# A change to a kernel

A Trainium2 kernel in raw Bass. Each change is traced through the code before it is run; then its result is given, and at the end why.

## The inputs

From the reference program:

~~~python
D_MODEL = 1024
BATCH = 1
SEQ = 1024
DEPTH = 1
CTX_LEN = 256
GRID_W = 64
D_MIX = D_MODEL
D_LRU = D_MIX // 2
LRU_BLOCKS = 8
LRU_BLOCK_W = D_LRU // LRU_BLOCKS
CONV_W = 4
LRU_C = 8.0
GLA_HEADS = 4
D_GLA_V = D_MIX - D_LRU
D_GLA_K = D_GLA_V // 2
GLA_DK = D_GLA_K // GLA_HEADS
GLA_DV = D_GLA_V // GLA_HEADS
GATE_RANK = 16
GATE_TAU = 16.0
GLA_CHUNK = 64
N_EXPERTS = 32
TOP_K = 4
D_EXPERT = D_MODEL
SWIGLU_LIMIT = 7.0
SWIGLU_ALPHA = 1.702
MOE_BLOCK = 128
N_MOD = 6
DEEPNORM_ALPHA = (2.0 * DEPTH) ** 0.25
DEEPNORM_BETA = (8.0 * DEPTH) ** -0.25
LN_EPS = 1e-5
RMS_EPS = 1e-6
SPLIT_SIZES = (D_LRU, D_LRU, D_GLA_K, D_GLA_K, D_GLA_V, D_GLA_V, GATE_RANK)
D_IN = sum(SPLIT_SIZES)
SPLIT_POINTS = tuple(sum(SPLIT_SIZES[:i + 1]) for i in range(len(SPLIT_SIZES) - 1))
kernel_name = "hymba_rglru_gla_moe_dit_layer"
f32 = jnp.float32
~~~

The reference program's inputs, by name, type and shape:

~~~text
x: float32 [1, 1024, 1024]
c: float32 [1, 1024]
ctx: float32 [1, 256, 1024]
c_ctx: float32 [1024]
w_ada: float32 [1, 1024, 6144]
b_ada: float32 [1, 6144]
w_in: float32 [1, 1024, 2576]
conv_w: float32 [1, 4, 512]
conv_b: float32 [1, 512]
lru_wa: float32 [1, 2, 8, 64, 64]
lru_ba: float32 [1, 2, 512]
lru_wx: float32 [1, 2, 8, 64, 64]
lru_bx: float32 [1, 2, 512]
lru_lam: float32 [1, 2, 512]
gla_wa: float32 [1, 2, 16, 256]
gla_ba: float32 [1, 2, 256]
gla_norm_g: float32 [1, 512]
w_out: float32 [1, 1024, 1024]
ln1_g: float32 [1, 1024]
ln1_b: float32 [1, 1024]
w_router: float32 [1, 1024, 32]
b_router: float32 [1, 32]
w_gate: float32 [1, 32, 1024, 1024]
b_gate: float32 [1, 32, 1024]
w_up: float32 [1, 32, 1024, 1024]
b_up: float32 [1, 32, 1024]
w_down: float32 [1, 32, 1024, 1024]
b_down: float32 [1, 32, 1024]
ln2_g: float32 [1, 1024]
ln2_b: float32 [1, 1024]
~~~

## The kernel

This version passes the check below. Parts that the changes do not touch are left out, as marked.

~~~python
import math
from contextlib import ExitStack
import concourse.bass as bass
from concourse import mybir
ALU = mybir.AluOpType
ACT = mybir.ActivationFunctionType
AX_X = mybir.AxisListType.X
F32 = mybir.dt.float32
I32 = mybir.dt.int32
U32 = mybir.dt.uint32
P = 128
BANK = 512
ds = bass.ds
class Chain:
    def __init__(self, eng, sem):
        self.eng, self.sem, self.n = eng, sem, 0
    def link(self, ins):
        self.n += 1
        ins.then_inc(self.sem, 1)
        self.eng.wait_ge(self.sem, self.n)
def layer(nc, x, c, ctx, c_ctx, w_ada, b_ada, w_in, conv_w, conv_b, lru_wa, lru_ba, lru_wx, lru_bx,
          lru_lam, gla_wa, gla_ba, gla_norm_g, w_out, ln1_g, ln1_b, w_router, b_router, w_gate,
          b_gate, w_up, b_up, w_down, b_down, ln2_g, ln2_b, out):
    SEQ, D = x.shape[1], x.shape[2]
    CTX = ctx.shape[1]
    L = SEQ + CTX
    GRID_W = 64
    ROWS = SEQ // GRID_W
    KD = D // P
    NT, NTC = SEQ // P, CTX // P
    D_LRU = conv_w.shape[2]
    JL = D_LRU // P
    DK, DV = 64, 128
    HEADS = (D - D_LRU) // DV
    PAIRS = HEADS // 2
    RANK = gla_wa.shape[2]
    CH = 64
    NCH, NCHC = SEQ // CH, CTX // CH
    NE, TOPK = w_router.shape[2], 4
    ALPHA = 2.0 ** 0.25
    LN_EPS, RMS_EPS = 1e-5, 1e-6
    LIMIT, SWIGLU = 7.0, 1.702
    HT, QR = 64, 32
    QW = D // 4
    MAXJ = NE - 1 + SEQ * TOPK // P
    OUTER, INNER = 16, 4
    assert OUTER * INNER >= MAXJ + 1
    JOBS = OUTER * INNER
    JW = JOBS + 4
    GUP, DNP = 8, 4
    NC = 8
    J_TYP, J_ORD, J_E, J_FIRST, J_LIVE, J_NJ, J_STORED, J_THREE = range(8)
    TROWS = OUTER * INNER + 4
    NOTOKEN = 1 << 20
    segs_all = [(0, 512), (512, 1024), (1024, L)]
    segs_lat = segs_all[:2]
    h2_dram = nc.dram_tensor("h2_rows", [SEQ, D], F32).ap()
    acc_dram = nc.dram_tensor("stream_rows", [SEQ, D], F32).ap()
    tab_dram = nc.dram_tensor("job_table", [P, NC], I32).ap()
    ctxs = ExitStack()
    with ctxs:
        def sb(name, shape, dt=F32):
            return ctxs.enter_context(nc.sbuf_tensor(name, shape, dt))
        def sem(name):
            return ctxs.enter_context(nc.semaphore(name))
# ... lines 66 to 76 left out
        tab = sb("tab", [1, NC * TROWS], I32)
        C_C, C_CTX, C_BADA, C_CONVW, C_CONVB = 0, 8, 16, 32, 48
        C_BA, C_BX, C_LAM, C_GBA, C_GN, NPAR = 52, 60, 68, 76, 80, 84
        AW = 45056
        arena = sb("arena", [P, AW])
        def reg(off, *shape):
            n = 1
            for s in shape:
                n *= s
            assert off + n <= AW
            v = arena[:, off:off + n]
            if len(shape) == 2:
                v = v.rearrange("p (a b) -> p a b", a=shape[0])
            if len(shape) == 3:
                v = v.rearrange("p (a b c) -> p a b c", a=shape[0], b=shape[1])
            if len(shape) == 4:
                v = v.rearrange("p (a b c d) -> p a b c d", a=shape[0], b=shape[1], c=shape[2])
            return v
        O_YT, O_XL, O_QT, O_KT, O_V, O_AL, O_U, O_L, O_W, O_Z = (
            0, 8192, 13312, 15360, 17920, 23040, 24320, 34560, 39680, 42752)
        YT = reg(O_YT, KD, SEQ)
        XL = reg(O_XL, JL, L)
        QT = reg(O_QT, PAIRS, SEQ)
        KT = reg(O_KT, PAIRS, L)
        V = reg(O_V, NT + NTC, HEADS * DV)
        AL = reg(O_AL, L)
        wada1 = [reg(off, 2, 4 * BANK) for off in (0, 4096, O_U, O_U + 4096)]
        AS = 2 * P
# ... lines 105 to 111 left out
        WRING = 3
# ... lines 113 to 122 left out
        NSLOT = 2 + NCH
# ... lines 124 to 138 left out
        O_RT = o
        o = O_X1 + 18432
        OH = reg(o, NT, TOPK, NE); o += 1024
# ... lines 142 to 146 left out
        ixf = reg(o, NT, 8); o += 64
        ev = reg(o, NT, TOPK); o += 32
        iot = reg(o, NE); o += 32
        assert o <= AW
        o = 18432
        tmpO = reg(o, NT, TOPK, NE); o += 1024
        Gx = reg(o, NT, NE); o += 256
        rt = reg(o, 16, NE); o += 512
        pos, posi = reg(o, NT, TOPK), reg(o + 32, NT, TOPK).bitcast(I32); o += 64
        slotf, jobf = reg(o, NT, TOPK), reg(o + 32, NT, TOPK); o += 64
        loi, hii = reg(o, NT, TOPK).bitcast(I32), reg(o + 32, NT, TOPK).bitcast(I32); o += 64
        empty = reg(o, 4, JOBS); o += 4 * JOBS
        over = reg(o, NT, NE); o += 256
# ... lines 160 to 166 left out
        assert o <= 24576
        slot_is = reg(O_X1, NT, TOPK, P)
        job_is = reg(O_X1 + 4096, NT, TOPK, JOBS, 2)
        lw = lruw[:, :, :].rearrange("p a b -> p (a b)")
        topw = lw[:, 512:544].rearrange("p (t k) -> p t k", t=NT)
# ... lines 172 to 184 left out
        CW = D // 4
# ... lines 186 to 189 left out
        tabc = small[:, 32:32 + NC].bitcast(I32)
        st, mv = small[:, 0:12], small[:, 12:14]
        ln_sum, ln_neg, ln_sq, ln_std, ln_r = (small[:, c:c + NT] for c in (16, 24, 40, 48, 56))
        fmask = reg(AW - P, P)
        eps_ln, eps_rms = sb("eps_ln", [P, 1]), sb("eps_rms", [P, 1])
        csil = sb("csil", [P, KD, 2])
        wa_sb = sb("wa_sb", [P, 2, 2 * P])
        decay = sb("decay", [P, 2, 2, NCH + NCHC])
        ssq, rr = par[:, C_BADA:C_BADA + 2 * NT], par[:, C_C:C_C + 2 * NT]
        ring = [reg(2048 * q, 2, D) for q in range(GUP + DNP)]
        o = O_X1 + 8192
        xg = reg(o, D); o += 1024
        xT = reg(o, KD, P); o += 1024
        gb = reg(o, D); o += 1024
        ub = reg(o, D); o += 1024
        sg = reg(o, D); o += 1024
        aT = reg(o, KD, P); o += 1024
        yb = reg(o, D); o += 1024
        ebias = reg(o, 3, D); o += 3072
        assert o <= AW
        xacc = reg(16384, 2, D)
        brow = adarow[0:1, 0:3, :].rearrange("p a b -> p (a b)")
        mod2 = ada1[:, :, :, :].rearrange("p a b c -> p (a b c)")[:, 0:2 * KD].rearrange("p (s k) -> p s k", s=2)
        fin = reg(0, NT, D)
        ln2r = reg(8192, 2, D)
        lnx = reg(10240, 2, D)
        EARLY = 4
        last_is = reg(O_X1 + 4096, EARLY, P)
        last_tok = lw[:, 620:621]
        psall = ctxs.enter_context(nc.psum_tensor("psall", [P, 8 * BANK], F32))
        ps = [psall[:, i * BANK:(i + 1) * BANK] for i in range(8)]
        psG, psU = psall[:, 0:2 * BANK], psall[:, 2 * BANK:4 * BANK]
        psT, psY = psall[:, 4 * BANK:6 * BANK], psall[:, 6 * BANK:8 * BANK]
        FULL = [(0, P, 0, 0, D)]
        HALF = [(HT * j, HT * j + HT, 0, BANK * j, BANK) for j in range(2)]
        QUARTER = [(QR * j, QR * j + QR, BANK, QW * j, QW) for j in range(4)]
        JOB_KINDS = {4: (FULL, 0, D), 3: (HALF + QUARTER, 0, BANK + QW), 2: (HALF, 0, BANK), 1: (QUARTER, BANK, BANK + QW)}
        QUARTER_AT = {1: 0, 3: HT}
        settled = sem("settled")
        var_ready, std_ready = sem("var_ready"), sem("std_ready")
        vch, ach, pch = sem("vector_chain"), sem("scalar_chain"), sem("pool_chain")
        const_ready = sem("const_ready")
        d_par, d_lruw, d_bada, d_wv = sem("d_par"), sem("d_lruw"), sem("d_bada"), sem("d_wv")
        d_wada = [sem(f"d_wada{i}") for i in range(4)]
        d_adaw, ada2_mm, arow1_out, arow1_ready, ada_summed = (
            sem("d_adaw"), sem("ada2_mm"), sem("arow1_out"), sem("arow1_ready"), sem("ada_summed"))
        d_x = [sem(f"d_x{i}") for i in range(3)]
        d_win = [sem(f"d_win{i}") for i in range(WRING)]
        par_turned, par_ready, cs_ready = sem("par_turned"), sem("par_ready"), sem("cs_ready")
        ada_used, ada1_ready, adarow_done = sem("ada_used"), sem("ada1_ready"), sem("adarow_done")
        x_turned, uT_act, uT_dve = sem("x_turned"), sem("uT_act"), sem("uT_dve")
        proj_done, proj_act, proj_dve, conv_started = sem("proj_done"), sem("proj_act"), sem("proj_dve"), sem("conv_started")
        lru_mm, lru_sig, lru_exp, lru_b2, lru_sqrt, lru_ix, lru_done, cl_ready = (
            sem("lru_mm"), sem("lru_sig"), sem("lru_exp"), sem("lru_b2"), sem("lru_sqrt"), sem("lru_ix"),
            sem("lru_done"), sem("cl_ready"))
# ... lines 245 to 260 left out
        x_scaled, x_stored = sem("x_scaled"), [sem("x_stored0"), sem("x_stored1")]
        iota_ready, top_exp_in, top_exp, tab_stored, tab_ready = (
            sem("iota_ready"), sem("top_exp_in"), sem("top_exp"), sem("tab_stored"), sem("tab_ready"))
        tab_col, moe_clear, mod_turned = sem("tab_col"), sem("moe_clear"), sem("mod_turned")
        y_biased, w_now = sem("y_biased"), sem("w_now")
        d_gu = [sem(f"d_gu{q}") for q in range(GUP)]
        d_dn = [sem(f"d_dn{q}") for q in range(DNP)]
# ... lines 268 to 275 left out
        d_fin = [sem(f"d_fin{t}") for t in range(NT)]
        d_ln2, ln2_scaled, fin_ready, fin_stored = (
            sem("d_ln2"), sem("ln2_scaled"), sem("fin_ready"), sem("fin_stored"))
        row_mid, row_sq = sem("row_mid"), sem("row_sq")
        JB = 5
        CQ, CK, CV = 2 * D_LRU, 2 * D_LRU + PAIRS * P, 2 * D_LRU + 2 * PAIRS * P
        CG = CV + HEADS * DV
        CA = CG + HEADS * DV
# ... lines 284 to 289 left out
        tiles += [("g", j, CG + j * P, P) for j in range(HEADS)]
        for n, (kind, j, c0, w) in enumerate(tiles):
            if n == JL:
                jobs += [("v", T, None, None) for T in range(NT + NTC)]
# ... lines 294 to 300 left out
        NPA, NPV = counts
# ... lines 302 to 317 left out
        def arena_rev(ap, n):
            return ap[:, n - 1::-1]
        def uT_in(n):
            v = ps[4 + n % 4]
            return v[:, :].rearrange("p (r w) -> p r w", w=GRID_W) if n < 16 else v[:, 0:CTX]
        def uT_out(n):
            return colmajor(uT[:, n % 8, 0:SEQ], 8 * (n // 8), 8) if n < 16 else uT[:, n % 8, SEQ:L]
        def grid_half(ap, seg):
            w0, w1 = seg[0] // ROWS, seg[1] // ROWS
            return ap.rearrange("p (r w) -> p w r", w=GRID_W)[:, w0:w1, :]
        def grid_cols(ap, w0, w1):
            return ap.rearrange("p (r w) -> p w r", w=GRID_W)[:, w0:w1, :]
        def half(ap):
            return ap[:, :].rearrange("p (w r) -> p w r", r=ROWS)
        def colmajor(ap, r0, nr):
            return ap.rearrange("p (w r) -> p r w", r=ROWS)[:, r0:r0 + nr, :]
        order = [[NCH + i for i in range(NCHC)] + list(range(NCH)),
                 [NCH + NCHC - 1 - i for i in range(NCHC)] + list(range(NCH))[::-1]]
        def slot(n):
            return n % 2 if n < NCHC else 2 + n - NCHC
        NS = NCHC + NCH
        def settle(eng):
            eng.sem_inc(settled, 1)
        KEY_GROUPS = [(0, [(0, t) for t in range(4)]), (1, [(0, t) for t in range(4, 8)]),
                      (2, [(0, 8), (0, 9), (1, 8), (1, 9)]), (3, [(1, t) for t in range(4)]),
                      (0, [(1, t) for t in range(4, 8)])]
        STATE_GROUPS = [list(range(8)), list(range(8, 16)), list(range(16, NS - 1))]
        def state_at(pr, g, d, n):
            before_ = 2 * sum(len(m) for m in STATE_GROUPS[:g]) + d * len(STATE_GROUPS[g])
            return 2 * pr * (NS - 1) + before_ + STATE_GROUPS[g].index(n) + 1
        def chunked(ap):
            return ap.rearrange("p (a b i) -> p b a i", a=4, b=KD)
        def natural(ap):
            return ap.rearrange("p (b a i) -> p b a i", a=4, b=KD)
        def o_at(T, h):
            return ps[4 + 2 * h + T // 4][:, (T % 4) * P:(T % 4 + 1) * P]
        def total(T):
            return psall[:, 2 * T * BANK:(2 * T + 2) * BANK] if T < EARLY else fin[:, T]
        block = ctxs.enter_context(nc.Block())
        @block.sync
        def _(sp):
            def rows(src, n):
                return src.rearrange("(a b) -> a b", b=P) if n else src
            at = [0]
            def param(ap, n):
                sp.dma_start(prow[at[0]:at[0] + n, :], ap).then_inc(d_par, 16)
                at[0] += n
# ... lines 365 to 381 left out
            def proj_tile(n):
                _, _, c0, w = tiles[n]
                if n >= WRING:
                    sp.wait_ge(proj_done, last_tile[n - WRING] + 1)
                sp.dma_start(wring[n % WRING][:, :, 0:w], win_v[:, :, c0:c0 + w]).then_inc(d_win[n % WRING], 16)
            def ada_piece(i):
                if i:
                    sp.wait_ge(ada_summed, i)
                c0 = 2 * D + i * AS
                sp.dma_start(wada2, wada_v[:, :, c0:c0 + AS]).then_inc(d_adaw, 16)
# ... lines 392 to 424 left out
            def gu_pieces(e, u):
                for q in range(GUP):
                    if u is not None:
                        sp.wait_ge(gu_used, GUP * u + (q + 1))
                    w_v = (w_gate, w_up)[q % 2][0].rearrange("e (q c p) n -> e q p c n", c=2, p=P)[:, q // 2]
                    sp.dma_start(ring[q], w_v[ds(e, 1)].rearrange("a p c n -> p (a c) n")).then_inc(d_gu[q], 16)
# ... lines 431 to 447 left out
            sp.wait_ge(tab_stored, 16)
            sp.dma_start(tab[0:1, :], tab_dram[0:TROWS].rearrange("a b -> (a b)").unsqueeze(0)).then_inc(tab_ready, 16)
            sp.wait_ge(tab_ready, 16)
            def dn_pieces(e, u):
                for q in range(DNP):
                    sp.wait_ge(dn_used, DNP * u + (q + 1))
                    w_v = w_down[0].rearrange("e (q c p) n -> e q p c n", c=2, p=P)[:, q]
                    sp.dma_start(ring[GUP + q], w_v[ds(e, 1)].rearrange("a p c n -> p (a c) n")).then_inc(d_dn[q], 16)
            def bias_rows(e):
                for g, b_v in enumerate((b_gate, b_up)):
                    sp.dma_start(brow[:, g * D:(g + 1) * D], b_v[0][ds(e, 1)]).then_inc(d_bias, 16)
            def down_row(e):
                sp.dma_start(brow[:, 2 * D:3 * D], b_down[0][ds(e, 1)]).then_inc(d_bdn, 16)
# ... lines 461 to 464 left out
            with sp.Fori(0, OUTER) as o4:
                live = sp.value_load(tab[0:1, ds(o4 * (INNER * NC) + J_LIVE, 1)], min_val=0, max_val=1)
                with sp.If(live > 0):
                    with sp.Fori(0, INNER) as i4:
                        u = o4 * INNER + i4
                        nxt = sp.value_load(tab[0:1, ds(u * NC + (2 * NC + J_FIRST), 1)], min_val=0, max_val=1)
                        with sp.If(nxt > 0):
                            e = sp.value_load(tab[0:1, ds(u * NC + (2 * NC + J_E), 1)], min_val=0, max_val=NE - 1)
                            spread = sp.value_load(tab[0:1, ds(u * NC + (NC + J_ORD), 1)], min_val=16, max_val=16 * NE)
                            sp.wait_ge(bias_spread, spread)
                            settle(sp)
                            bias_rows(e)
                            gu_pieces(e, u)
                        now = sp.value_load(tab[0:1, ds(u * NC + (NC + J_FIRST), 1)], min_val=0, max_val=1)
                        with sp.If(now > 0):
                            ed = sp.value_load(tab[0:1, ds(u * NC + (NC + J_E), 1)], min_val=0, max_val=NE - 1)
                            with sp.If(u > 0):
                                spread = sp.value_load(tab[0:1, ds(u * NC + J_ORD, 1)], min_val=16, max_val=16 * NE)
                                sp.wait_ge(bdn_spread, spread)
                                settle(sp)
                            down_row(ed)
                            dn_pieces(ed, u)
                        sp.nop()
                    sp.nop()
            njobs = sp.value_load(tab[0:1, J_NJ:J_NJ + 1], min_val=SEQ * TOPK // P, max_val=MAXJ)
            others = sp.value_load(tab[0:1, ds(njobs * NC + J_STORED, 1)], min_val=16, max_val=16 * P)
            sp.wait_ge(gu_used, njobs * GUP)
            settle(sp)
            for i, v in enumerate((ln2_g, ln2_b)):
                sp.dma_start(ln2r[:, i], v.partition_broadcast(P).rearrange("p a n -> p (a n)")).then_inc(d_ln2, 16)
            sp.wait_ge(y_stored, others)
            settle(sp)
            for t in range(EARLY):
                sp.dma_start(fin[:, t], acc_dram[t * P:(t + 1) * P, :]).then_inc(d_fin[t], 16)
            sp.wait_ge(y_stored, njobs * 16)
            settle(sp)
            for t in range(EARLY, NT):
                sp.dma_start(fin[:, t], acc_dram[t * P:(t + 1) * P, :]).then_inc(d_fin[t], 16)
            for t in range(NT):
                sp.wait_ge(fin_ready, t + 1)
                sp.dma_start(out[0, t * P:(t + 1) * P, :], fin[:, t]).then_inc(fin_stored, 16)
            sp.wait_ge(fin_stored, 16 * NT)
        def gate_up(pe, kind, u, order_, k0, k1):
            if k0 == 0:
                pe.wait_ge(xT_ready, u + 1)
                pe.wait_ge(gu_free, u + 1)
            sweeps = {4: ("full",), 3: ("half", "quarter"), 2: ("half",), 1: ("quarter",)}[kind]
            for sweep in sweeps:
                for k in range(k0, k1):
                    for g in range(2):
                        q = 2 * (k // 2) + g
                        if k % 2 == 0 and sweep == sweeps[0]:
                            pe.wait_ge(d_gu[q], order_)
                            if kind < 4:
                                settle(pe)
                        w = ring[q][:, k % 2]
                        if sweep == "full":
                            for s in range(2):
                                mm = pe.matmul(ps[2 * g + s], xT[:, k, :], w[:, s * BANK:(s + 1) * BANK],
                                               start=(k == 0), stop=(k == KD - 1))
                        if sweep == "half":
                            for j in range(2):
                                mm = pe.matmul(ps[2 * g][HT * j:HT * j + HT, :], xT[:, k, 0:HT], w[:, j * BANK:(j + 1) * BANK],
                                               start=(k == 0), stop=(k == KD - 1), skip_group_check=True)
                        if sweep == "quarter":
                            r = slice(QUARTER_AT[kind], QUARTER_AT[kind] + QR)
                            for j in range(4):
                                mm = pe.matmul(ps[2 * g + 1][QR * j:QR * j + QR, 0:QW], xT[:, k, r], w[:, j * QW:(j + 1) * QW],
                                               start=(k == 0), stop=(k == KD - 1), skip_group_check=True)
                        if k % 2 and sweep == sweeps[-1]:
                            mm.then_inc(gu_used, 1)
        def down(pe, kind, u, order_):
# ... lines 537 to 540 left out
            for sweep in sweeps:
                for k in range(KD):
                    if k % 2 == 0 and sweep == sweeps[0]:
                        pe.wait_ge(d_dn[k // 2], order_)
                        if kind < 4:
                            settle(pe)
                    w = ring[GUP + k // 2][:, k % 2]
                    if sweep == "full":
# ... lines 549 to 576 left out
        def job_row(eng, regs, row):
            eng.reg_load(regs, tab[0:1, ds(row * NC, len(regs))])
        def typ_of(eng, reg):
            return eng.snap(reg, min_val=0, max_val=4)
        def ord_of(eng, reg, bounded):
            eng.reg_alu(bounded, reg, 16, ALU.max)
            return eng.snap(bounded, min_val=16, max_val=16 * NE)
        def turn(pe, src, n, first=0):
            for k in range(first, n):
                mm = pe.transpose(psT[:, k * P:(k + 1) * P], src[:, k * P:(k + 1) * P], ident[:, :])
            return mm
# ... lines 588 to 600 left out
            def turn_ada():
                pe.wait_ge(arow1_ready, 4)
                for q in range(2 * KD):
                    j, m = q // 4, q % 4
                    r = slice(32 * j, 32 * j + 2)
                    mm = pe.transpose(ps[j][:, 2 * m:2 * m + 2], arow1[r, m * P:(m + 1) * P], ident[r, r])
                mm.then_inc(arow1_out, 1)
# ... lines 608 to 684 left out
            def turn_keys(pr):
                pe.wait_ge(qk_decayed, 4 * pr + 4)
                for g, (bank, group) in enumerate(KEY_GROUPS):
                    if g == 4:
                        pe.wait_ge(ke_ready, 5 * pr + 1)
                    for c, (d, t) in enumerate(group):
                        mm = pe.transpose(ps[bank][:, c * P:(c + 1) * P], gLA[:, d, t * P:(t + 1) * P], ident[:, :])
                    mm.then_inc(ke_turned, 1)
# ... lines 693 to 705 left out
            def scores(pr, T):
                if T >= 2:
                    pe.wait_ge(sc_ready, 2 * (NT * pr + T - 1))
                for d in range(2):
                    for h in range(2):
                        mm = pe.matmul(ps[2 * (T % 2) + h][:, d * P:(d + 1) * P],
                                       gK[pr][64 * h:64 * h + 64, d, T * P:(T + 1) * P],
                                       gQ[pr][64 * h:64 * h + 64, d, T * P:(T + 1) * P], start=True, stop=True)
                mm.then_inc(sc_mm, 1)
# ... lines 715 to 730 left out
            def mix(pr):
                pe.wait_ge(s_ready, 2 * (pr + 1) * (NS - 1))
                scores(pr, 0)
                for T in range(NT):
                    if T + 1 < NT:
                        scores(pr, T + 1)
                    outputs(pr, T)
            def turn_outputs(pr):
                for T in range(NT):
                    pe.wait_ge(on_act, NT * pr + 4 * (T // 4) + 4)
                    if pr:
                        pe.wait_ge(on_dve, 4 * (T // 4) + 4)
                    for h in range(2):
                        mm = pe.transpose(o_at(T, h), gN[:, T, h, :], ident[:, :])
                    mm.then_inc(on_turned, 1)
# ... lines 746 to 763 left out
            def ranks(T):
                pe.wait_ge(sel_ready, T + 1)
                if T:
                    pe.matmul(ps[7][:, T * NE:(T + 1) * NE], ones[:, :], Mc[:, T - 1, :], start=True, stop=False,
                              skip_group_check=True)
                pe.matmul(ps[7][:, T * NE:(T + 1) * NE], tri[:, :], Mx[:, T, :], start=(T == 0), stop=True,
                          skip_group_check=True).then_inc(rank_mm, 1)
            def out_lru(t):
                if t >= 2:
                    pe.wait_ge(y_gated, 2 * (t - 1))
                for s in range(2):
                    for k in range(JL):
                        pe.matmul(ps[2 * (t % 2) + s][:, :], YT[:, k, t * P:(t + 1) * P],
                                  wout[:, k, s * BANK:(s + 1) * BANK], start=(k == 0), stop=False)
            def out_gla(t):
                for s in range(2):
                    for k in range(JL, KD):
                        mm = pe.matmul(ps[2 * (t % 2) + s][:, :], YT[:, k, t * P:(t + 1) * P],
                                       wout[:, k, s * BANK:(s + 1) * BANK], start=False, stop=(k == KD - 1))
                    mm.then_inc(out_mm, 1)
            def turn_rows(T):
                pe.wait_ge(x1_ready, T + 1)
                if T >= 1:
                    pe.wait_ge(h2T_ready, 2 * T)
                for k in range(KD):
                    mm = pe.transpose(ps[4 + k // 4][:, (k % 4) * P:(k % 4 + 1) * P],
                                      X1[:, T, k * P:(k + 1) * P], ident[:, :])
                    if k % 4 == 3:
                        mm.then_inc(h2_turned, 1)
            def first_rows(T):
                pe.wait_ge(list_in, T + 1)
                pe.matmul(ps[0][:, 0:TOPK], first_is[:, T, :], id1[:, T, :], start=(T == 0), stop=(T == NT - 1),
                          skip_group_check=True).then_inc(list_mm, 1)
            def logits(T):
                if T == 0:
                    pe.wait_ge(d_rt, 32)
                pe.wait_ge(h2T_ready, 2 * T + 2)
                if T >= 1:
                    pe.wait_ge(sel_ready, T)
                for k in range(KD):
                    mm = pe.matmul(ps[6][:, 0:NE], h2T[:, k, :], wrt[:, k, :],
                                   start=(k == 0), stop=(k == KD - 1))
                mm.then_inc(logit_mm, 1)
                if T >= 1:
                    ranks(T - 1)
# ... lines 809 to 890 left out
            def sum_rows(T, w, rows, first):
                for h in range(2):
                    mm = pe.matmul(ps[2 * T + h], w, rows[:, h * BANK:(h + 1) * BANK], start=first, stop=not first)
                return mm
# ... lines 895 to 904 left out
        def _(act):
# ... lines 906 to 920 left out
            def logit_size(pr, d):
                n = 3 * (2 * pr + d)
                if pr:
                    act.wait_ge(qk_decayed, 4 * pr)
                gbias = par[:, C_GBA + d * PAIRS + pr:C_GBA + d * PAIRS + pr + 1]
                for b, (s0, s1) in enumerate(segs_all):
                    act.wait_ge(z_min, n + b + 1)
                    act.activation(gBC[d][:, s0:s1], ps[JB + b][:, 0:s1 - s0], ACT.Abs, bias=gbias).then_inc(z_abs, 1)
            def log_term(pr, d):
                n = 2 * pr + d
                act.wait_ge(z_abs, 3 * n + 3)
                act.activation(gBC[d], gBC[d], ACT.Exp, scale=-1.0).then_inc(z_log, 1)
                act.wait_ge(z_log, 2 * n + 1)
                act.activation(gBC[d], gBC[d], ACT.Ln, bias=1.0).then_inc(z_log, 1)
            def decays(pr, d):
                n = 2 * pr + d
                act.wait_ge(cum_step, 8 if pr else 2 * n + 2)
                act.activation(gQ[pr][:, d], gBC[d][:, 0:SEQ], ACT.Exp, scale=1.0 / 16).then_inc(eq_act, 1)
                act.activation(gK[pr][:, d], gBC[d][:, 0:SEQ], ACT.Exp, scale=-1.0 / 16).then_inc(eq_act, 1)
                act.wait_ge(ends_in, 2 * n + 2)
                act.activation(gLA[:, d], gLA[:, d], ACT.Exp, scale=1.0 / 16).then_inc(ends_exp, 1)
                act.activation(decay[:, pr, d], decay[:, pr, d], ACT.Exp, scale=1.0 / 16).then_inc(ends_exp, 1)
# ... lines 943 to 1001 left out
            def keys_out(pr):
                for g, (bank, group) in enumerate(KEY_GROUPS):
                    act.wait_ge(ke_turned, 5 * pr + g + 1)
                    if pr and g == 0:
                        act.wait_ge(s_ready, 2 * (NS - 1))
                    for d in sorted({d for d, _ in group}):
                        c = [i for i, (e, _) in enumerate(group) if e == d]
                        t = [group[i][1] for i in c]
                        mm = act.copy(gKT[:, d, t[0]:t[-1] + 1, :],
                                      ps[bank][:, c[0] * P:(c[-1] + 1) * P].rearrange("p (a b) -> p a b", b=P))
                    mm.then_inc(ke_ready, 1)
            def squares(pr, T):
                act.wait_ge(o_mm, NT * pr + 4 * (T // 4) + 4)
                if pr and T == 0:
                    act.wait_ge(rms_root, 1)
                    act.wait_ge(on_turned, NT)
                for h in range(2):
                    mm = act.activation(gN[:, T, h, :], o_at(T, h),
                                        ACT.Square, accum_out=ssq[:, 2 * T + h:2 * T + h + 1])
                mm.then_inc(ssq_ready, 1)
            def root(pr):
                act.wait_ge(ssq_ready, NT * (pr + 1))
                if pr:
                    act.wait_ge(rr_ready, pr)
                act.activation(ssq[:, :], ssq[:, :], ACT.Sqrt, scale=1.0 / DV, bias=eps_rms[:, :]).then_inc(rms_root, 1)
            def scaled(pr, T, h):
                return act.activation(gN[:, T, h, :], o_at(T, h),
                                      ACT.Copy, scale=rr[:, 2 * T + h:2 * T + h + 1])
# ... lines 1030 to 1051 left out
            def std(n):
                act.wait_ge(var_ready, n + 1)
                act.activation(small[:, 48:49], small[:, 13:14], ACT.Sqrt, bias=eps_ln[:, :]).then_inc(std_ready, 1)
# ... lines 1055 to 1096 left out
            def row_total(T):
                if T < EARLY:
                    act.wait_ge(half_mm, 3 + T)
                else:
                    act.wait_ge(d_fin[T], 16)
                act.activation(lnx[:, 0], total(T), ACT.Copy, accum_out=ln_sum[:, T:T + 1]).then_inc(row_mid, 1)
            def row_mean(T):
                act.wait_ge(row_mid, 2 * T - 1)
                act.activation(ln_neg[:, T:T + 1], ln_sum[:, T:T + 1], ACT.Copy, scale=-1.0 / D).then_inc(row_mid, 1)
            def row_squares(T):
                act.wait_ge(row_mid, 2 * T)
                act.activation(lnx[:, 1], total(T), ACT.Square, bias=ln_neg[:, T:T + 1],
                               accum_out=ln_sq[:, T:T + 1]).then_inc(row_sq, 1)
            def row_std(T):
                act.wait_ge(row_sq, T)
                act.activation(ln_std[:, T:T + 1], ln_sq[:, T:T + 1], ACT.Sqrt, scale=1.0 / D, bias=eps_ln[:, :]).then_inc(std_ready, 1)
            row_total(1)
            act.wait_ge(var_ready, NT + 1)
            act.activation(ln_std[:, 0:1], mv[:, 1:2], ACT.Sqrt, bias=eps_ln[:, :]).then_inc(std_ready, 1)
            row_mean(1)
            for T in range(1, NT):
# ... lines 1118 to 1124 left out
        def _(dve):
# ... lines 1126 to 1165 left out
            def logit_min(pr, d):
                n = 3 * (2 * pr + d)
                gbias = par[:, C_GBA + d * PAIRS + pr:C_GBA + d * PAIRS + pr + 1]
                for b, (s0, s1) in enumerate(segs_all):
                    dve.wait_ge(z_mm, n + b + 1)
                    dve.tensor_scalar(gZ[pr][:, d, s0:s1], ps[JB + b][:, 0:s1 - s0], gbias, 0.0, ALU.add, ALU.min).then_inc(z_min, 1)
            def cumulate(pr, d):
# ... lines 1173 to 1189 left out
                dve.tensor_copy(decay[:, pr, d].unsqueeze(2), btot).then_inc(ends_in, 1)
                dve.tensor_tensor(ke3, btot.to_broadcast([P, NS, CH]), bc3, ALU.subtract).then_inc(ends_in, 1)
            def decayed(pr, d):
                n = 2 * pr + d
                dve.wait_ge(eq_act, 2 * n + 1)
                dve.tensor_tensor(gQ[pr][:, d], gQ[pr][:, d], QT[:, pr], ALU.mult)
                dve.wait_ge(eq_act, 2 * n + 2)
                dve.tensor_tensor(gK[pr][:, d], gK[pr][:, d], KT[:, pr, 0:SEQ], ALU.mult).then_inc(qk_decayed, 1)
                dve.wait_ge(ends_exp, 2 * n + 1)
                dve.tensor_tensor(gLA[:, d], gLA[:, d], KT[:, pr], ALU.mult).then_inc(qk_decayed, 1)
            nconv = 0
            for what, i in plan:
# ... lines 1202 to 1236 left out
                elif what == "scan":
# ... lines 1238 to 1250 left out
                    else:
                        link(dve.tensor_tensor_scan(arena_rev(lT, SEQ), arena_rev(lA, SEQ), arena_rev(lC, SEQ), last,
                                                    ALU.mult, ALU.add))
                        dve.tensor_tensor(lH[:, j], lH[:, j], lT[:, 0:SEQ], ALU.add).then_inc(lru_done, 1)
                        dve.wait_ge(lru_done, i + 1)
                if what != "job":
# ... lines 1257 to 1315 left out
            def causal(pr, T):
                dve.wait_ge(sc_mm, NT * pr + T + 1)
                if T >= 2 or pr:
                    dve.wait_ge(o_mm, NT * pr + T - 1)
                if T < 2 and not pr:
                    dve.wait_ge(gla_const, 2)
                for h in range(2):
                    dve.copy_predicated(gSc[:, T % 2, h], masks[:, :, :],
                                        ps[2 * (T % 2) + h][:, 0:2 * P].rearrange("p (d b) -> p d b", d=2)).then_inc(sc_ready, 1)
            def invert(pr):
                dve.wait_ge(rms_root, pr + 1)
                if pr:
                    dve.wait_ge(on_act, NT)
                dve.reciprocal(rr[:, :], ssq[:, :]).then_inc(rr_ready, 1)
            def gate_outputs(pr):
                for T in range(NT):
                    dve.wait_ge(on_turned, NT * pr + 4 * (T // 4) + 4)
                    for h in range(2):
                        H = 2 * pr + h
                        yv = YT[:, JL + H].rearrange("p (r w) -> p w r", w=GRID_W)[:, 8 * T:8 * T + 8, :]
                        ov = o_at(T, h).rearrange("p (w r) -> p w r", r=ROWS)
                        dve.scalar_tensor_tensor(out=yv, in0=ov, scalar=par[:, C_GN + H:C_GN + H + 1], in1=yv, op0=ALU.mult,
                                                 op1=ALU.mult).then_inc(gla_done, 1)
# ... lines 1339 to 1367 left out
            def stats(v):
                for s in range(2):
                    link(dve.bn_stats(st[:, 6 * s:6 * s + 6], v[:, s * BANK:(s + 1) * BANK]))
                link(dve.bn_aggr(mv, st))
                dve.nop().then_inc(var_ready, 1)
                nstat[0] += 1
                dve.wait_ge(std_ready, nstat[0])
                link(dve.reciprocal(small[:, 49:50], small[:, 48:49]))
# ... lines 1376 to 1393 left out
            def first_ranks(T, done):
                dve.wait_ge(rank_mm, done)
                link(dve.tensor_copy(rank0[:, T:T + 1], ps[7][:, T * NE:T * NE + 1]))
            def first_slots(T):
                dve.tensor_scalar(first_is[:, T, :], slots, rank0[:, T:T + 1], Mx[:, T, 0:1], ALU.is_equal,
                                  ALU.mult).then_inc(list_in, 1)
            for t in range(NT):
                yv = ybuf[:, t % 2]
                if t == 1:
                    dve.wait_ge(iota_ready, 3)
                    link(dve.tensor_copy(iot, ioti2))
                    link(dve.tensor_copy(slots, iota_i))
# ... lines 1406 to 1438 left out
            select(NT - 1)
            dve.tensor_tensor(ev, mx8[:, :, 0:TOPK], mx8[:, :, 0:1].to_broadcast([P, NT, TOPK]), ALU.subtract).then_inc(top_exp_in, 1)
            def weigh(u, kind, order_):
                parts, lo, hi = JOB_KINDS[kind]
# ... lines 1443 to 1445 left out
                if kind in (1, 3):
                    mm = dve.tensor_copy(wcolq, row_w[:, 2 if kind == 1 else 3, ds(u, 1)])
                mm.then_inc(w_now, 1)
                dve.wait_ge(dn_used, u * DNP + DNP)
                dve.wait_ge(bdn_spread, order_)
# ... lines 1451 to 1453 left out
                mm.then_inc(y_biased, 1)
                dve.wait_ge(w_now, u + 1)
                dve.wait_ge(y_biased, u + 2)
                for p0, p1, c, b, n in parts:
# ... lines 1458 to 1461 left out
            def turn_rows_in():
                dve.transpose(xT.rearrange("p b (t s) -> p t b s", t=4), xg.rearrange("p (t b i) -> p t b i", t=4, b=KD)).then_inc(xT_ready, 1)
# ... lines 1464 to 1493 left out
            def cumulative(dst, src):
                link(dve.tensor_tensor_scan(r(dst), r(ON), r(src), 0.0, ALU.mult, ALU.add))
            dve.wait_ge(list_mm, NT)
            dve.tensor_tensor(first4, ps[0][:, 0:TOPK], quarter_of, ALU.mult).then_inc(list_ready, 1)
            link(dve.tensor_scalar(r(CNT)[:, 0:1], r(CNT)[:, 0:1], 1.0, None, ALU.max))
            link(dve.tensor_scalar(ri(T0), r(CNT), float(QR - 1), None, ALU.add))
# ... lines 1500 to 1514 left out
            U = small[:, 16:32]
# ... lines 1516 to 1546 left out
            dve.nop().then_inc(y_biased, 2)
            dve.nop().then_inc(w_now, 1)
            dve.nop().then_inc(gu_free, 1)
            pad_of = r(PAD).unsqueeze(1).to_broadcast([P, NT, NE])
# ... lines 1551 to 1616 left out
            with dve.Fori(0, OUTER) as o4:
                with dve.If(typ_of(dve, typ_p) + typ_of(dve, typ_c) > 0):
                    with dve.Fori(0, INNER) as i4:
                        u = o4 * INNER + i4
                        with dve.If(typ_of(dve, typ_p) + typ_of(dve, typ_c) > 0):
# ... lines 1622 to 1626 left out
                            with dve.If(typ_of(dve, typ_n) > 0):
                                dve.reg_alu(rows_n, typ_n, 16, ALU.mult)
                                dve.reg_alu(rows_in, rows_in, rows_n, ALU.add)
                                dve.reg_alu(wait_n, rows_in, 64, ALU.max)
                                rows_due = dve.snap(wait_n, min_val=64, max_val=64 * JOBS)
                                dve.wait_ge(xg_ready, rows_due)
                                settle(dve)
                                dve.wait_ge(gu_used, u * GUP + GUP)
                                settle(dve)
                                turn_rows_in()
                            order_ = ord_of(dve, ord_c, wait_c)
                            by_kind(dve, typ_of(dve, typ_c), lambda kind: swiglu(u, kind))
                            with dve.If(tp > 0):
                                orderp = ord_of(dve, ord_p, wait_p)
                                with dve.If(typ_of(dve, typ_c) < 1):
                                    link(dve.tensor_copy(last_tok, tok_f[:, 0, ds(u, 1)]))
                                    for T in range(EARLY):
                                        link(dve.tensor_scalar(last_is[:, T, :], slots, float(P * T), last_tok, ALU.add, ALU.is_equal))
                                by_kind(dve, tp, lambda kind: weigh(u, kind, orderp))
                                dve.nop()
                            for to, of in ((typ_p, typ_c), (ord_p, ord_c), (typ_c, typ_n), (ord_c, ord_n)):
                                dve.reg_mov(to, of)
                        dve.nop()
                    dve.nop()
            dve.wait_ge(d_ln2, 32)
            dve.wait_ge(half_mm, 3)
            for s in range(2):
                link(dve.bn_stats(st[:, 6 * s:6 * s + 6], total(0)[:, s * BANK:(s + 1) * BANK]))
            link(dve.bn_aggr(mv, st))
            dve.nop().then_inc(var_ready, 1)
            for T in range(NT):
                if T:
                    dve.wait_ge(row_sq, T)
                dve.scalar_tensor_tensor(out=fin[:, T], in0=total(T), scalar=ln_neg[:, T:T + 1] if T else mv[:, 0:1],
                                         in1=ln2r[:, 0], op0=ALU.add if T else ALU.subtract, op1=ALU.mult).then_inc(ln2_scaled, 1)
                dve.wait_ge(std_ready, NT + T + 1)
                link(dve.reciprocal(ln_r[:, T:T + 1], ln_std[:, T:T + 1]))
                dve.wait_ge(ln2_scaled, T + 1)
                dve.scalar_tensor_tensor(out=fin[:, T], in0=fin[:, T], scalar=ln_r[:, T:T + 1], in1=ln2r[:, 1],
                                         op0=ALU.mult, op1=ALU.add).then_inc(fin_ready, 1)
        @block.gpsimd
        def _(pool):
            ch = Chain(pool, pch)
            link = ch.link
            link(pool.memset(ident[:, :], 0.0))
            pool.affine_select(out=ident[:, :], in_=ident[:, :], compare_op=ALU.not_equal, fill=1.0, base=0,
                               pattern=[[-1, P]], channel_multiplier=1).then_inc(const_ready, 1)
            link(pool.memset(wa_sb[:, :, :], 0.0))
            pool.memset(lruw[:, :, :], 0.0).then_inc(const_ready, 1)
            link(pool.memset(ones[:, :], 1.0))
            link(pool.memset(eps_ln[:, :], LN_EPS))
            link(pool.memset(eps_rms[:, :], RMS_EPS))
            link(pool.affine_select(out=tri[:, :], in_=ones[:, :], compare_op=ALU.is_gt, fill=0.0, base=0,
                                    pattern=[[1, P]], channel_multiplier=-1))
            mf = fmask
            for d in range(2):
                sgn = 1 - 2 * d
                link(pool.affine_select(out=mf, in_=ones[:, :], compare_op=ALU.is_ge, fill=0.0, base=0,
                                        pattern=[[sgn, P]], channel_multiplier=-sgn))
                if d == 0:
                    link(pool.memset(mf[0:CH, CH:P], 0.0))
                else:
                    link(pool.memset(mf[CH:P, 0:CH], 0.0))
                link(pool.tensor_copy(masks[:, d, :], mf))
# ... lines 1691 to 1695 left out
            for t in range(NT):
                pool.wait_ge(x1_ready, t + 1)
                if t == 0:
                    pool.iota(tokid, pattern=[[P, NT], [0, TOPK]], base=0, channel_multiplier=1).then_inc(iota_ready, 1)
                    pool.iota(ioti2, pattern=[[1, NE]], base=0, channel_multiplier=0).then_inc(iota_ready, 1)
                    link(pool.iota(tok1, pattern=[[0, 1]], base=0, channel_multiplier=1))
                    pool.iota(iota_i, pattern=[[1, P]], base=0, channel_multiplier=0).then_inc(iota_ready, 1)
                if t >= 2:
                    pool.wait_ge(h2_stored[t % 2], 16 * (t // 2))
# ... lines 1705 to 1710 left out
            def gather(col, n, kind):
                pool.tensor_copy(gidx.bitcast(I32).unsqueeze(2), tok_g[:, :, col]).then_inc(gidx_ready, 1)
                pool.wait_ge(gidx_ready, n)
                settle(pool)
                rows_in(kind)
            def rows_in(kind):
                for t in range(kind):
                    pool.indirect_dma_start(out=xg[:, CW * t:CW * (t + 1)], out_offset=None,
                                            in_=h2_dram.rearrange("a (j n) -> (a j) n", n=CW),
                                            in_offset=bass.IndirectOffsetOnAxis(ap=gidx[:, t:t + 1], axis=0)).then_inc(xg_ready, 16)
            def scatter(u, kind):
# ... lines 1722 to 1726 left out
                pool.wait_ge(sidx_ready, u + 1)
                settle(pool)
                def add_rows(index, cols, n):
                    to = acc_dram.rearrange("a (j n) -> (a j) n", j=n) if n > 1 else acc_dram
                    return pool.indirect_dma_start(out=to, out_offset=bass.IndirectOffsetOnAxis(ap=index, axis=0),
                                                   in_=yb[:, cols], in_offset=None, bounds_check=n * SEQ - 1,
                                                   oob_is_err=False, compute_op=ALU.add)
                if kind == 4:
                    add_rows(sidx, slice(0, D), 1).then_inc(y_stored, 16)
                if kind == 3:
                    done = pool.value_load(tab[0:1, ds(u * NC + J_THREE, 1)], min_val=16, max_val=16 * NE)
                    add_rows(sidxq, slice(BANK, BANK + QW), 4).then_inc(yq_stored, 16)
                    pool.wait_ge(yq_stored, done)
                    settle(pool)
                if kind in (2, 3):
                    add_rows(sidx, slice(0, BANK), 2).then_inc(y_stored, 16)
# ... lines 1743 to 1753 left out
            pool.wait_ge(moe_clear, 2)
            t2 = pool.value_load(tab[0:1, 2 * NC + J_TYP:2 * NC + J_TYP + 1], min_val=0, max_val=4)
            by_kind(pool, t2, lambda kind: gather(slice(2, 3), 2, kind))
            def spread_rows():
                pool.partition_broadcast(ebias[:, 0:2].rearrange("p a n -> p (a n)"), brow[:, 0:2 * D]).then_inc(bias_spread, 16)
            def spread_down():
                pool.partition_broadcast(ebias[:, 2], brow[:, 2 * D:3 * D]).then_inc(bdn_spread, 16)
# ... lines 1761 to 1764 left out
            with pool.Fori(0, OUTER) as o4:
                live = pool.value_load(tab[0:1, ds(o4 * (INNER * NC) + J_LIVE, 1)], min_val=0, max_val=1)
                with pool.If(live > 0):
                    with pool.Fori(0, INNER) as i4:
                        u = o4 * INNER + i4
                        t2 = pool.value_load(tab[0:1, ds(u * NC + (3 * NC + J_TYP), 1)], min_val=0, max_val=4)
                        with pool.If(t2 > 0):
                            pool.wait_ge(xT_ready, u + 2)
                            settle(pool)
                            by_kind(pool, t2, lambda kind: gather(ds(u + 3, 1), u + 3, kind))
                            pool.nop()
                        tp = pool.value_load(tab[0:1, ds(u * NC + J_TYP, 1)], min_val=0, max_val=4)
                        with pool.If(tp > 0):
                            with pool.If(u > 1):
                                stored = pool.value_load(tab[0:1, ds(u * NC + J_STORED, 1)], min_val=16, max_val=16 * P)
                                pool.wait_ge(y_stored, stored)
                                settle(pool)
                            pool.nop().then_inc(yb_free, 1)
                        nxt = pool.value_load(tab[0:1, ds(u * NC + (2 * NC + J_FIRST), 1)], min_val=0, max_val=1)
                        with pool.If(nxt > 0):
                            ordn = pool.value_load(tab[0:1, ds(u * NC + (2 * NC + J_ORD), 1)], min_val=16, max_val=16 * NE)
                            pool.wait_ge(gu_free, u + 2)
                            settle(pool)
                            pool.wait_ge(d_bias, ordn * 2)
                            settle(pool)
                            spread_rows()
                        with pool.If(tp > 0):
                            pool.wait_ge(y_dve, u + 2)
                            settle(pool)
                            tc = pool.value_load(tab[0:1, ds(u * NC + (NC + J_TYP), 1)], min_val=0, max_val=4)
                            with pool.If(tc < 1):
                                for T in range(EARLY):
                                    pool.wait_ge(d_fin[T], 16)
                            by_kind(pool, tp, lambda kind: scatter(u, kind))
                            pool.nop()
                        now = pool.value_load(tab[0:1, ds(u * NC + (NC + J_FIRST), 1)], min_val=0, max_val=1)
                        with pool.If(now > 0):
                            ordc = pool.value_load(tab[0:1, ds(u * NC + (NC + J_ORD), 1)], min_val=16, max_val=16 * NE)
                            pool.wait_ge(y_biased, u + 2)
                            settle(pool)
                            pool.wait_ge(d_bdn, ordc)
                            settle(pool)
                            spread_down()
                        pool.nop()
                    pool.nop()
_INS = ['x', 'c', 'ctx', 'c_ctx', 'w_ada', 'b_ada', 'w_in', 'conv_w', 'conv_b', 'lru_wa', 'lru_ba', 'lru_wx', 'lru_bx',
        'lru_lam', 'gla_wa', 'gla_ba', 'gla_norm_g', 'w_out', 'ln1_g', 'ln1_b', 'w_router', 'b_router', 'w_gate',
        'b_gate', 'w_up', 'b_up', 'w_down', 'b_down', 'ln2_g', 'ln2_b']
def kernel(**inputs):
    import numpy as _np
    import concourse.bacc as _bacc
    from concourse import mybir as _mybir
    from concourse.bass_utils import run_bass_kernel_spmd as _run
    nc = _bacc.Bacc("TRN2", target_bir_lowering=False, num_devices=1)
    arrays, args = {}, []
    for name in _INS:
        a = _np.ascontiguousarray(inputs[name])
        arrays[f"in_{name}_dram"] = a
        args.append(nc.dram_tensor(f"in_{name}_dram", a.shape, _mybir.dt.from_np(a.dtype), kind="ExternalInput").ap())
    args.append(nc.dram_tensor("out_dram", inputs["x"].shape, _mybir.dt.float32, kind="ExternalOutput").ap())
    layer(nc, *args)
    r = _run(nc, [arrays], core_ids=[0])
    return r.results[0]["out_dram"]
~~~

## The check

Each version is built for the chip and then run in the instruction-level simulator with its race detector on. The run must end, and the outputs must be finite and agree with the reference within bounds. A version can fail by a data race, a semaphore race, a deadlock, NaN or inf, wrong values, a read of memory that it has not written, or a refusal by the build. The simulator fills memory that was never written with NaN and refuses most reads of bytes that still belong to an earlier tile.

## Change 1, to the kernel above

~~~diff
--- before.py
+++ after.py
@@ -214,6 +214,7 @@
         ln2r = reg(8192, 2, D)
         lnx = reg(10240, 2, D)
         EARLY = 4
+        BY_POOL = (1, 4)
         last_is = reg(O_X1 + 4096, EARLY, P)
         last_tok = lw[:, 620:621]
         psall = ctxs.enter_context(nc.psum_tensor("psall", [P, 8 * BANK], F32))
@@ -500,8 +501,11 @@
             settle(sp)
             for t in range(EARLY, NT):
                 sp.dma_start(fin[:, t], acc_dram[t * P:(t + 1) * P, :]).then_inc(d_fin[t], 16)
-            for t in range(NT):
-                sp.wait_ge(fin_ready, t + 1)
+            for t in (0, 2, 1, 3, 5, 4, 6, 7):
+                if t in BY_POOL:
+                    sp.wait_ge(iota_ready, 4 + BY_POOL.index(t))
+                else:
+                    sp.wait_ge(fin_ready, t + 1 - len([p for p in BY_POOL if p < t]))
                 sp.dma_start(out[0, t * P:(t + 1) * P, :], fin[:, t]).then_inc(fin_stored, 16)
             sp.wait_ge(fin_stored, 16 * NT)
         def gate_up(pe, kind, u, order_, k0, k1):
@@ -1660,6 +1664,9 @@
                 dve.scalar_tensor_tensor(out=fin[:, T], in0=total(T), scalar=ln_neg[:, T:T + 1] if T else mv[:, 0:1],
                                          in1=ln2r[:, 0], op0=ALU.add if T else ALU.subtract, op1=ALU.mult).then_inc(ln2_scaled, 1)
                 dve.wait_ge(std_ready, NT + T + 1)
+                if T in BY_POOL:
+                    dve.reciprocal(ln_r[:, T:T + 1], ln_std[:, T:T + 1]).then_inc(w_now, 1)
+                    continue
                 link(dve.reciprocal(ln_r[:, T:T + 1], ln_std[:, T:T + 1]))
                 dve.wait_ge(ln2_scaled, T + 1)
                 dve.scalar_tensor_tensor(out=fin[:, T], in0=fin[:, T], scalar=ln_r[:, T:T + 1], in1=ln2r[:, 1],
@@ -1807,6 +1814,13 @@
                             spread_down()
                         pool.nop()
                     pool.nop()
+            last_job = pool.value_load(tab[0:1, J_NJ:J_NJ + 1], min_val=SEQ * TOPK // P, max_val=MAXJ)
+            for i, T in enumerate(BY_POOL):
+                pool.wait_ge(ln2_scaled, T + 1)
+                pool.wait_ge(w_now, last_job + (2 + i))
+                settle(pool)
+                link(pool.tensor_tensor(out=fin[:, T], in0=fin[:, T], in1=ln_r[:, T:T + 1].to_broadcast([P, D]), op=ALU.mult))
+                pool.tensor_tensor(out=fin[:, T], in0=fin[:, T], in1=ln2r[:, 1], op=ALU.add).then_inc(iota_ready, 1)
 _INS = ['x', 'c', 'ctx', 'c_ctx', 'w_ada', 'b_ada', 'w_in', 'conv_w', 'conv_b', 'lru_wa', 'lru_ba', 'lru_wx', 'lru_bx',
         'lru_lam', 'gla_wa', 'gla_ba', 'gla_norm_g', 'w_out', 'ln1_g', 'ln1_b', 'w_router', 'b_router', 'w_gate',
         'b_gate', 'w_up', 'b_up', 'w_down', 'b_down', 'ln2_g', 'ln2_b']
~~~

### Trace

1. Hunks, in order.
   - `BY_POOL = (1, 4)`: a Python tuple.
   - SP output loop: order 0, 2, 1, 3, 5, 4, 6, 7. Tiles 1 and 4 wait on `iota_ready` 4 and 5, the others on a reduced `fin_ready`.
   - DVE final loop: for T in (1, 4) the reciprocal increments `w_now`, and `continue` drops the last scale-and-add with its `fin_ready`.
   - Pool tail: a value_load of `J_NJ`, waits on `ln2_scaled` and `w_now`, two `tensor_tensor` on `fin[:, T]`, and an increment of `iota_ready`.

2. SP counts. DVE now raises `fin_ready` for T = 0, 2, 3, 5, 6, 7, giving 1 to 6. SP waits t+1 minus the smaller pool tiles: t=0 gives 1; t=2 gives 3-1=2; t=3 gives 3; t=5 gives 6-2=4; t=6 gives 5; t=7 gives 6. Each value equals the count on completion of that very tile. Eight stores still bring `fin_stored` to 128 = 16*NT.

3. Does `iota_ready` stand at 3 before the tail? Printed Pool increments are `tokid`, `ioti2` and `iota_i`; `tok1` goes through `link`. The sum is 3, and DVE's `dve.wait_ge(iota_ready, 3)` at t == 1 agrees. The tail adds 4 after T=1 and 5 after T=4, matching `4 + BY_POOL.index(t)`. Could a new increment satisfy DVE's old wait? Pool raises 4 only after `ln2_scaled >= 2`, which DVE posts long after passing that wait. All five increments come from Pool, and 5 is behind 4: the `link` wait on T=4's multiply stands between, and each Q7 core performs its share of T=1's add before that multiply. SP's two waits therefore name one increment each.

4. What is `w_now` when the loop is over? Before the loops, `dve.nop().then_inc(w_now, 1)` makes it 1. `weigh` does `mm.then_inc(w_now, 1)` and then `dve.wait_ge(w_now, u + 1)`. Rows are offset by one: at trip u, Pool reads the previous type from row u and the current from row u+1, so job j sits in row j+1. First call at u=1: the count is 2 and the wait is 2. Middle, u=20: 21 and 21. Last, u=njobs: njobs+1. Parts of `weigh` are left out, but the printed waits `u + 1` on `w_now` and `u + 2` on `y_biased` (initially 2) fit one increment per call. The reciprocals then give njobs+2 for T=1 and njobs+3 for T=4.

5. Pool waits `last_job + (2 + i)`: njobs+2, then njobs+3. `J_NJ` in row 0 is the same cell that SP loads as `njobs`, used there as `njobs * GUP` and `njobs * 16`, so it is the number of jobs. Could T=4's wait be met early? Only T=4's reciprocal brings njobs+3. All increments are DVE's own, in its FIFO. A short count would hang and a long one would race; neither appears from the printed lines.

6. Pool's first multiply reads `fin[:, 1]` and `ln_r[:, 1:2]`. DVE writes the former with `.then_inc(ln2_scaled, 1)`; every T still increments it, so T=1 gives 2 and T=4 gives 5, exactly `T + 1`. The reciprocal writes the latter and carries `w_now` itself, so the increment denotes completion. Both reads are covered.

7. The second Pool operation reads the product in place. Consecutive Pool instructions are not ordered across cores, by the Trainium skill's GPSIMD page, but each core here stays on its own partitions, and `link` also waits on the multiply. The static chain count could be disturbed by a hidden link inside a Pool loop; the printed Pool loops contain none, and `scatter` is partly left out, so nothing is claimed about its lines.

8. Is `ln2r[:, 1]` there for Pool, which does not wait on `d_ln2`? DVE passes `dve.wait_ge(d_ln2, 32)` before any `ln2_scaled` increment, so Pool's wait carries that order; 32 covers both 16-increment loads. Nothing printed later rewrites that region: `lnx` begins at 10240, where `ln2r` ends.

9. Who else touches `fin[:, 1]` and `fin[:, 4]` in the tail? `fin[:, 1]` is words 1024 to 2047, first loaded by SP and summed by PE into PSUM. DVE writes it after `row_sq >= 1`, and ACT reached that through `half_mm` 4. For T=4, ACT reads `fin[:, 4]` in its total and squares, after `d_fin[4]`; DVE overwrites only at `row_sq >= 4`. Pool follows DVE, and SP's store follows Pool's increment. Later DVE trips use other rows of `fin` and other columns of `ln_r`.

10. Dropped waits: `continue` skips the `vch` link and DVE's own `ln2_scaled` wait for T=1 and T=4. These guarded only the removed operation, and `link` increments its Python count only when called, so the chain stays consistent. At T=2 the wait `ln2_scaled >= 3` still includes the earlier scalings.

11. Legality: Pool operands are `fin`, `ln_r` and `ln2r`, all in the SBUF arena or `small`; GPSIMD cannot access PSUM, by the Trainium skill's PSUM page, and `total(1)` in PSUM is read by DVE and ACT alone. Shapes are [128, 1024], with a [128, 1] column broadcast along the free dimension. No allocation grows. `last_job + (2 + i)` has the form of the register waits already printed, and `settle(pool)` follows it.

12. Is there a cycle? Pool's tail needs DVE's final loop, which needs ACT's statistics and PE's sums. Those need the last scatter and SP's loads, all issued ahead: Pool finishes its job loop first, and SP issues loads for tiles 4 to 7 before its first output wait. DVE never waits for Pool's tail, so the chain runs DVE to Pool to SP only.

13. Values: for both tiles the result is ((total + neg mean) * g) * r + b, the former formula in fp32.

14. No fault is found. The riskiest access is Pool's read of `ln_r` and `fin[:, T]`, closed by `pool.wait_ge(w_now, last_job + (2 + i))` with `ln2_scaled`. Its remaining risk lies in left-out lines that might alter `w_now`, `iota_ready` or the Pool chain. The forecast is a pass.

Verdict before the run: it passes the check (chance of passing: 88 in 100).

### Result

The version passed the check.

## Why change 1 passed

A near version was refused by the build:

~~~text
ValueError: I-6714: Engine Pool is invalid for TensorScalarPtr instruction. Must be DVE. A scalar_tensor_tensor runs only on the Vector engine (DVE), and the compiler refuses the program. Use nc.vector.scalar_tensor_tensor
  line 1839, in kernel: layer(nc, *args)
  line 1674, in layer: @block.gpsimd
  line 1822, in _: pool.scalar_tensor_tensor(out=fin[:, T], in0=fin[:, T], scalar=ln_r[:, T:T + 1], in1=ln2r[:, 1],
~~~

From that version to this one:

~~~diff
--- before.py
+++ after.py
@@ -1820,6 +1820,6 @@
                 pool.wait_ge(w_now, last_job + (2 + i))
                 settle(pool)
-                pool.scalar_tensor_tensor(out=fin[:, T], in0=fin[:, T], scalar=ln_r[:, T:T + 1], in1=ln2r[:, 1],
-                                          op0=ALU.mult, op1=ALU.add).then_inc(iota_ready, 1)
+                link(pool.tensor_tensor(out=fin[:, T], in0=fin[:, T], in1=ln_r[:, T:T + 1].to_broadcast([P, D]), op=ALU.mult))
+                pool.tensor_tensor(out=fin[:, T], in0=fin[:, T], in1=ln2r[:, 1], op=ALU.add).then_inc(iota_ready, 1)
 _INS = ['x', 'c', 'ctx', 'c_ctx', 'w_ada', 'b_ada', 'w_in', 'conv_w', 'conv_b', 'lru_wa', 'lru_ba', 'lru_wx', 'lru_bx',
         'lru_lam', 'gla_wa', 'gla_ba', 'gla_norm_g', 'w_out', 'ln1_g', 'ln1_b', 'w_router', 'b_router', 'w_gate',
~~~

The opcode could most easily have broken. The near version issued `pool.scalar_tensor_tensor(...)`, and the build stopped with "Engine Pool is invalid for TensorScalarPtr instruction. Must be DVE". This version splits the same arithmetic into a `pool.tensor_tensor` multiply, with `ln_r` broadcast to [P, D], and a `pool.tensor_tensor` add. The deciding rule comes from the message: `scalar_tensor_tensor` runs only on the Vector engine. The GPSIMD page describes a `TENSOR_TENSOR` add on that engine, and the pass shows that the build accepts both forms.

The split creates an in-place dependency, which `link(...)` on the multiply closes. Pool waits for that completion before the add, which carries `iota_ready`.

The handoffs also hold. `pool.wait_ge(ln2_scaled, T + 1)` covers DVE's scaling, at 2 and 5. `w_now` starts at 1 and gains one per job, so the two reciprocals bring it to njobs+2 and njobs+3, just what `last_job + (2 + i)` names. SP's `4 + BY_POOL.index(t)` follows three earlier printed `iota_ready` increments. `ln2r` is ordered because DVE waits `d_ln2` 32 before any `ln2_scaled` increment. The near run was refused at build, so it shows nothing about these waits, and no run of this split without `link` is shown.

On a chip. No chip run of this version is shown, and a pass in the simulator leaves that open.

The trace in hindsight. The forecast was right. Steps 4 and 5 decided the handoff to Pool, step 2 the reordered `fin_ready` counts, and step 7 the link between the two Pool instructions. Recounted: `fin_ready` 1 to 6, `iota_ready` 4 and 5, `ln2_scaled` 2 and 5, `w_now` njobs+2 and njobs+3. Step 11 tested operand memory and shape without naming support for the opcode, the very point on which the near version fell. Step 4 rested on `weigh`, step 7 on `scatter` and step 9 on the summing lines, each partly left out. The pass settles the doubt in step 14, that unseen lines might alter `w_now`, `iota_ready` or the Pool chain, for the simulator only.

To carry over. When elementwise work moves from DVE to Pool, check that Pool accepts the opcode itself as well as the operands' memory. If one fused instruction becomes two in place, check the completion wait between them and recount every reused semaphore.
